# A change to a kernel

A Trainium2 kernel in raw Bass. Each change is traced through the code before it is run; then its result is given, and at the end why.

## The inputs

From the reference program:

~~~python
D_MODEL = 1024
BATCH = 1
SEQ = 512
DEPTH = 2
CTX_LEN = 256
GRID_W = 64
D_MIX = D_MODEL
ML_HEADS = 4
ML_DV = D_MIX // (2 * ML_HEADS)
ML_DK = ML_DV // 2
ML_CHUNK = 64
CONV_W = 5
NA_HEADS = 8
NA_DH = (D_MIX - ML_HEADS * ML_DV) // NA_HEADS
NA_WIN_H = 8
NA_WIN_W = 16
NA_QB = 16
NA_BAND_W = 2 * NA_WIN_W
ROPE_BASE = 10000.0
PEER_HEADS = 8
PEER_NKEYS = 128
PEER_EXPERTS = PEER_NKEYS * PEER_NKEYS
PEER_TOPK = 16
PEER_DKEY = 256
PEER_TB = 128
N_MOD = 6
ML_QK_W = 2 * ML_HEADS * ML_DK
ML_V_W = ML_HEADS * ML_DV
ML_G_W = 4 * ML_HEADS
NA_W = NA_HEADS * NA_DH
D_IN = ML_QK_W + 2 * ML_V_W + ML_G_W + 3 * NA_W
DEEPNORM_ALPHA = (2.0 * DEPTH) ** 0.25
DEEPNORM_BETA = (8.0 * DEPTH) ** -0.25
LN_EPS = 1e-5
kernel_name = 'hybrid_mlstm_natten_peer_dit'
_drawn_inputs = setup_inputs
def setup_inputs(seed: int = 0) -> dict:
    key = jax.random.key(seed)
    ks = jax.random.split(key, 20)
    f32 = jnp.float32
    def nrm(k, shape, scale):
        return scale * jax.random.normal(k, shape, f32)
    L = DEPTH
    gate_base = jnp.repeat(jnp.array([0.0, 3.0, 0.0, 3.0], f32), ML_HEADS)
    return {
        'x': nrm(ks[0], (BATCH, SEQ, D_MODEL), 1.0),
        'c': nrm(ks[1], (BATCH, D_MODEL), 1.0),
        'ctx': nrm(ks[2], (BATCH, CTX_LEN, D_MODEL), 1.0),
        'c_ctx': nrm(ks[3], (D_MODEL,), 1.0),
        'ada_w': nrm(ks[4], (L, D_MODEL, N_MOD * D_MODEL), D_MODEL ** -0.5),
        'ada_b': nrm(ks[5], (L, N_MOD * D_MODEL), 0.02),
        'w_in': nrm(ks[6], (L, D_MODEL, D_IN), D_MODEL ** -0.5),
        'b_gate': gate_base + nrm(ks[7], (L, ML_G_W), 0.1),
        'conv_w': nrm(ks[8], (L, CONV_W, ML_QK_W), CONV_W ** -0.5),
        'ml_norm_w': 1.0 + nrm(ks[9], (L, ML_V_W), 0.1),
        'na_rpb': nrm(ks[10], (L, NA_HEADS, 2 * NA_WIN_H - 1, 2 * NA_WIN_W - 1), 0.1),
        'w_out': nrm(ks[11], (L, D_MIX, D_MODEL), DEEPNORM_BETA * D_MIX ** -0.5),
        'ln1_w': 1.0 + nrm(ks[12], (L, D_MODEL), 0.1),
        'ln1_b': nrm(ks[13], (L, D_MODEL), 0.02),
        'peer_wq': nrm(ks[14], (L, D_MODEL, PEER_HEADS * PEER_DKEY), D_MODEL ** -0.5),
        'peer_keys': nrm(ks[15], (L, PEER_HEADS, 2, PEER_NKEYS, PEER_DKEY // 2), (PEER_DKEY // 2) ** -0.5),
        'peer_up': nrm(ks[16], (L, PEER_EXPERTS, D_MODEL), D_MODEL ** -0.5),
        'peer_down': nrm(ks[17], (L, PEER_EXPERTS, D_MODEL), DEEPNORM_BETA),
        'ln2_w': 1.0 + nrm(ks[18], (L, D_MODEL), 0.1),
        'ln2_b': nrm(ks[19], (L, D_MODEL), 0.02),
    }
def setup_inputs(seed=0):
    import zlib
    import numpy as np
    out = dict(_drawn_inputs(seed))
    spreads = {}
    factors = {'na_rpb': 4.967}
    for name, (base, spread) in spreads.items():
        noise = np.random.default_rng([zlib.crc32(name.encode()), seed]).standard_normal(out[name].shape)
        drawn = base * np.exp(spread * noise) if base else spread * noise
        out[name] = jnp.asarray(drawn.astype(out[name].dtype))
    for name, factor in factors.items():
        out[name] = (out[name] * factor).astype(out[name].dtype)
    return out
~~~

## The kernel

This version passes the check below. Parts that the changes do not touch are left out, as marked.

~~~python
import itertools
from contextlib import ExitStack
import numpy as np
import concourse.bass as bass
from concourse import mybir
F32 = mybir.dt.float32
U32 = mybir.dt.uint32
BF16 = mybir.dt.bfloat16
ALU = mybir.AluOpType
ACT = mybir.ActivationFunctionType
AX = mybir.AxisListType
P = 128
D = 1024
KD = D // P
L = 2
CTX, SEQ = 256, 512
NT, NCT = (CTX + SEQ) // P, CTX // P
T = CTX + SEQ
GRID_W = 64
ROWS = SEQ // GRID_W
MLH, DV, DK = 4, 128, 64
NAH, DH = 8, 64
QB, BAND, WIN = 16, 32, 16
NBAND = GRID_W // QB
BAND_LO = [min(max(b * QB - WIN // 2, 0), GRID_W - BAND) for b in range(NBAND)]
LOC = ROWS * BAND
# ... lines 27 to 35 left out
MASKED = -1.0e30
# ... lines 37 to 45 left out
ADA_STRIDE = KD + 1
def ada_vectors(i):
    return [(2 * i + g // 2, g % 2) for g in range(4)]
def ada_after_job(n):
    m = n - ADA_FIRST_JOB
    group, k = 1 + m // ADA_STRIDE, m % ADA_STRIDE
# ... lines 52 to 55 left out
C_ID, C_ROT, C_TRI, C_IOTA, C_KEEP, C_MASK, C_COS, C_SIN, C_END = 0, 128, 256, 512, 528, 528, 1552, 2064, 2576
def shape_constants():
# ... lines 58 to 68 left out
    for b in range(NBAND):
# ... lines 70 to 73 left out
        c[:, C_MASK + b * LOC:C_MASK + (b + 1) * LOC] = np.tile(np.where(ok, 0.0, MASKED), (1, ROWS))
# ... lines 75 to 81 left out
    def __init__(self, eng, sem, token=None):
        self.eng, self.sem, self.token, self.n = eng, sem, token, 0
# ... lines 84 to 158 left out
    at, kept = {}, {}
# ... lines 160 to 202 left out
JOB_SLOTS = 4
# ... lines 204 to 229 left out
    count, out = {"v": 0, "a": 0}, []
# ... lines 231 to 234 left out
def build(nc, xin, cT, consts, ada_w, ada_b, w_in, wg, bg, convw, ml_norm_w, bias, w_out, ln1, wqT, keysT,
          updown, ln2, mod_d, negm_d, out):
    with ExitStack() as ctx:
# ... lines 238 to 240 left out
        CN = sb("CN", [P, C_KEEP])
# ... lines 242 to 249 left out
        ident = CN[:, C_ID:C_ID + P]
        rot = CN[:, C_ROT:C_ROT + P]
        iota = CN[:, C_IOTA:C_IOTA + TOPK]
        class Region:
            def __init__(self, at=0):
                self.at = at
            def __call__(self, *shape):
                n = int(np.prod(shape))
                v = arena[:, self.at:self.at + n]
                self.at += n
                assert self.at <= ARENA_W, self.at
                if len(shape) == 2:
                    return v.rearrange("p (a b) -> p a b", a=shape[0])
                if len(shape) == 3:
                    return v.rearrange("p (a b c) -> p a b c", a=shape[0], b=shape[1])
                if len(shape) == 4:
                    return v.rearrange("p (a b c d) -> p a b c d", a=shape[0], b=shape[1], c=shape[2])
                return v
# ... lines 268 to 283 left out
        sigo = r(NT, 512)
# ... lines 285 to 356 left out
        def nq_grid(l, c):
            v = nqx[:, c, :] if l else nq[:, c, CTX:T]
            return v.rearrange("p (b r c) -> p r b c", b=NBAND, r=ROWS)
# ... lines 360 to 364 left out
        def head_tiles(at):
            r = Region(at)
            return [r(NT, 512), r(NT * MLH, 2), r(NT * MLH), r(2, 6), r(4, 2), r(2, 2), r(512), r(NT * MLH)], r.at
# ... lines 368 to 370 left out
        negm = [[Region(mixT_end)(MLH, T), Region(vband_at)(MLH, T)], [Region(wv1_at)(MLH, T), Region(lines_at)(MLH, T)]]
        decay = [[negm[0][0], Region(early_heads_end)(MLH, T)], negm[1]]
        wd_at = lines_at
        small_of = []
        for at in (vband_at + MLH * T, line_at[5]):
            r = Region(at)
            small_of.append([r(2, 2, STATES), r(2, 2, STATES - 1), r(2, NT, MLH)])
        kw_of = [Region(vband_at)(2, STATES, MLH, DK), Region(states_end)(2, STATES, MLH, DK)]
        assert states_end + 2 * STATES * MLH * DK <= line_at[1]
        vlat_at = ARENA_W - 512 - ADA_GROUP - (NT - NCT) * 512
        qe_at = vlat_at + (NT - NCT) * 512
        qe_of = [[Region(qe_at)(2, STATES * P), Region(qe_at + 2 * STATES * P)(2, STATES * P)],
                 [Region(wv1_at + MLH * T)(2, SEQ), Region(sigo_at)(2, SEQ)]]
        biasb_at = proj_top
        assert early_heads_end + MLH * T <= vlat_at and wv1_at == biasb_at
        bias_at = [heads_top, heads_top + 4 * LOC, heads_top + 8 * LOC, biasb_at, biasb_at + 4 * LOC, vml_at, vml_at + 4 * LOC, vml_at + 8 * LOC]
        biasb = [Region(at)(4, LOC) for at in bias_at]
        assert heads_top + 12 * LOC <= wtok_at + KD * 512 and vml_at + 12 * LOC <= sigo_at
        r = Region(biasb_at + 8 * LOC)
        probT = [r(512) for _ in range(JOB_SLOTS - 1)] + [Region(ARENA_W - 512)(512)]
        nmax = r(JOB_SLOTS)
        rsum = r(JOB_SLOTS)
        rinv = r(JOB_SLOTS)
        no_bias_at = r.at
        no_bias = r(CTX)
        assert r.at <= qe_at and heads_top + KD * D >= lines_at
        def bias_group(n):
            return (0, 3) if n < 3 else (1, 2) if n < 5 else (2, 3)
        def bias_row(n, head):
            at = bias_at[n] + head * LOC
# ... lines 401 to 408 stand in the diff
        wk = r(2 * PH, KD, NKEY)
        wk_heads = wk.rearrange("p (h f) k n -> p h f k n", f=2)
        sc2r, sh2r = r(D), r(D)
        uTs = r(KD, P)
        u_next = r(D)
        assert r.at <= mixer_top
# ... lines 415 to 417 left out
        assert vml_at + NCT * MLH * (DV + 1) <= ahead_scores_at and ahead_scores_at + PH * 2 * NKEY <= sigo_at + NCT * 512
# ... lines 419 to 442 left out
        assert r.at <= heads_top
# ... lines 444 to 446 left out
        assert r.at <= wd_at + KEEP_LOW
# ... lines 448 to 472 left out
        ps = [psum[:, i, :] for i in range(8)]
        sems = {}
        def sem(name):
            if name not in sems:
                sems[name] = ctx.enter_context(nc.semaphore(name))
            return sems[name]
# ... lines 479 to 486 left out
        def clear_scope(e, scope, ch):
            for name, x in sems.items():
                if name.startswith(scope):
                    ins = e.sem_clear(x)
            ch.link(ins)
# ... lines 492 to 503 left out
        def _(e):
            e.dma_start(sT[:], cT).then_inc(sem("c_loaded"), 16)
            for g in range(4):
                e.dma_start(adab0[32 * g:32 * g + 32, :], bias_of[0, 0, g:g + 1, :].to_broadcast([32, 512])).then_inc(sem("adab0_loaded"), 16)
            for n in range(KD // 2):
                e.dma_start(adaw[:, n], ada_w[0].rearrange("(k p) n -> p k n", p=P)[:, 2 * n:2 * n + 2, 0:ADA_GROUP]).then_inc(sem(f"adaw_loaded{n}"), 16)
            e.dma_start(CN[:], consts[:, 0:C_KEEP]).then_inc(sem("const_loaded"), 16)
# ... lines 511 to 514 left out
            for l in range(L):
                jobs = proj_jobs(l)
                t0 = 0 if l < L - 1 else NCT
                nwrow = heads_of[l][6]
# ... lines 519 to 531 left out
                e.dma_start(cosr, consts[:, C_COS:C_COS + SEQ]).then_inc(sem("mixer.rotary_loaded"), 16)
                e.dma_start(sinr, consts[:, C_SIN:C_SIN + SEQ]).then_inc(sem("mixer.rotary_loaded"), 16)
# ... lines 534 to 548 left out
                def load_negm(d):
                    for o in range(2):
                        e.dma_start(negm[l][d][:, 2 * o:2 * o + 2, :], negm_d[l, d:d + 1, o:MLH:2, :].to_broadcast([P, 2, T])).then_inc(sem(f"mixer.negm_loaded{d}"), 16)
                def load_pairs(d):
                    parts = [(0, NCT * P, T)] if l else ([(0, P, T)] if d == 0 else [(0, 0, P), (1, NCT * P, T)])
                    for s, a, b in parts:
                        for o in range(2):
                            e.dma_start(qe_of[l][d][o * DK:(o + 1) * DK, :, s * P:s * P + b - a],
                                        negm_d[l, d:d + 1, o:MLH:2, a:b].to_broadcast([DK, 2, b - a])).then_inc(sem(f"mixer.pairs_loaded{d}"), 16)
# ... lines 558 to 586 left out
                if l == 0:
# ... lines 588 to 591 left out
                    e.wait_ge(sem("mixer.proj_mm"), last_job(jobs, "K"))
                    load_negm(0)
                    e.wait_ge(sem("mixer.proj_mm"), last_job(jobs, "V"))
                    load_tok(2)
                    e.wait_ge(sem("mod_row"), ADA_GROUPS)
# ... lines 597 to 614 stand in the diff
                    e.wait_ge(sem("mixer.state_kept"), 2 * STATES)
# ... lines 616 to 622 stand in the diff
                load_wo()
                meet(e, "sp")
                cnd = 1
                if l == 0:
                    e.wait_ge(sem("mod_stored"), 64 * len(STORED_GROUPS))
                def mod_row(dst, cnd, v, name):
                    e.dma_start(dst, mod_d[l, cnd:cnd + 1, v * D:(v + 1) * D].to_broadcast([P, D])).then_inc(sem(name), 16)
# ... lines 630 to 633 left out
                e.dma_start(ln1r[:].rearrange("p a b -> p (a b)"), ln1[l:l + 1, :].to_broadcast([P, 2 * D])).then_inc(sem("experts.row1_loaded"), 16)
# ... lines 635 to 645 left out
                e.dma_start(ln2r[:].rearrange("p a b -> p (a b)"), ln2[l:l + 1, :].to_broadcast([P, 2 * D])).then_inc(sem("experts.row2_loaded"), 16)
# ... lines 647 to 657 left out
        def _(e):
            def ada_columns(l, rows):
                for cb in range(4):
                    mm = e.transpose(ps[7][:, cb * P:(cb + 1) * P], rows[:, cb * P:(cb + 1) * P], ident)
                mm.then_inc(sem("modcol_t"), 1)
            def ada_slice(group, k):
                m = (group - 1) * KD + k
                e.wait_ge(sem(f"adak_loaded{m % 2}"), 16 * (m // 2 + 1))
                if k == 0:
                    e.wait_ge(sem("mod_row"), group)
                    e.wait_ge(sem("modcol_kept"), (group - 1) // ADA_PER_LAYER + 1)
# ... lines 669 to 684 left out
            for l in range(L):
                q_ctx = l < L - 1
                t0 = 0 if q_ctx else NCT
# ... lines 688 to 691 left out
                def tile_scores(t):
                    s = len(s_no)
                    s_no.append(t)
                    if s >= 2:
                        e.wait_ge(sem("mixer.w_ready"), s - 1)
# ... lines 697 to 702 left out
                def turn_k(t):
                    x = len(k_no)
                    k_no.append(t)
                    if l == 0:
                        if x == 0:
                            e.wait_ge(sem("mod_row"), ADA_GROUPS)
                        if x >= 1:
                            e.wait_ge(sem("mixer.k_ready"), x)
                    elif x >= 2:
                        e.wait_ge(sem("mixer.k_ready"), x - 1)
# ... lines 713 to 727 left out
                def state(x):
                    n, c = x // 2, x % 2
                    if x == 0:
                        for w in "va":
                            e.wait_ge(sem(f"mixer.proj_evac_{w}"), sum(j[3] == w for j in jobs))
                        e.wait_ge(sem("mixer.k_ready"), NT)
# ... lines 734 to 822 left out
                def head_sums(g):
                    j, c = t0 + g // 2, g % 2
                    if c == 0:
                        e.wait_ge(sem("mixer.w_ready"), g // 2 + 1)
                    if g == 0:
                        e.wait_ge(sem("mixer.state_kept"), 2 * STATES)
                        e.wait_ge(sem("mixer.q_ready"), 2)
                    if g >= 2:
                        e.wait_ge(sem("mixer.h_done"), 2 * g - 2)
# ... lines 832 to 841 left out
                def scores(p):
# ... lines 843 to 846 left out
                    if b < NBAND:
                        for rows, bank in heads:
                            kb = nk[rows, c, CTX:T].rearrange("p (r w) -> p r w", w=GRID_W)[:, :, BAND_LO[b]:BAND_LO[b] + BAND]
                            e.matmul(bank[:, 0:LOC], nq_block(l, rows, c, b), kb, start=True, stop=True)
                    for rows, bank in heads:
                        mm = e.matmul(bank[:, LOC:512], nq_block(l, rows, c, b), nk[rows, c, 0:CTX], start=True, stop=True)
                    mm.then_inc(sem("mixer.s_att"), 1)
                for g in range(2 * (NT - t0)):
                    head_sums(g)
                    if g == 2:
                        e.wait_ge(sem("mixer.w_ready"), NT - t0)
                        scores(0)
                        scores(1)
                def bank_for(item):
                    s = items.index(item)
                    if s >= 2:
                        kind, i = items[s - 2]
                        e.wait_ge(sem("mixer.pT_ready" if kind == "job" else "mixer.mlT_evac"), i + 1)
                    return ps[4 + s % 2]
                def turn(n):
                    e.wait_ge(sem("mixer.p_ready"), n + 1)
                    if n == 0:
                        e.wait_ge(sem("mixer.bands_placed"), 16 * BAND_DMAS)
                        e.wait_ge(sem("mixer.h_done"), MLH * (NT - t0) - 2)
                    if n == 2:
                        e.wait_ge(sem("mixer.h_done"), MLH * (NT - t0))
                    bank = bank_for(("job", n))
                    for a in range(0 if pairs[n // 2][0] < NBAND else 2, 4):
                        mm = e.transpose(bank[:, a * P:(a + 1) * P], prob[:, n % JOB_SLOTS, a * P:(a + 1) * P], ident)
                    mm.then_inc(sem("mixer.pT_mm"), 1)
                def values(p):
# ... lines 878 to 881 left out
                    first = 0 if b < NBAND else 2
                    for a in range(first, 4):
                        vt = 2 * b + a if a < 2 else 2 * NBAND + a - 2
                        for o in (0, DH):
                            mm = e.matmul(ps[OUT_BANK[p % 2]][o:o + DH, 0:P], vband[:, vt, c * P + o:c * P + o + DH],
                                          probT[(2 * p + o // DH) % JOB_SLOTS][:, a * P:(a + 1) * P], start=(a == first), stop=(a == 3))
                    mm.then_inc(sem("mixer.o_mm"), 1)
                def turn_mlstm(k):
                    e.wait_ge(sem("mixer.mlout"), k + 1)
                    bank = bank_for(("tile", k))
                    for h in range(MLH):
                        mm = e.transpose(bank[:, h * P:(h + 1) * P], H[:, t0 + k, h * P:(h + 1) * P], ident)
                    mm.then_inc(sem("mixer.mlT"), 1)
                for p in range(len(pairs) + 2):
# ... lines 896 to 902 left out
                    k = mlstm_tile_at(p, 2, NT - t0)
# ... lines 904 to 906 left out
                nt = NT - t0
# ... lines 908 to 1079 left out
        def _(e):
            ch = Chain(e, sem("act_chain"))
# ... lines 1082 to 1085 left out
            for l in range(L):
                q_ctx = l < L - 1
                t0 = 0 if q_ctx else NCT
# ... lines 1089 to 1126 left out
                for n, (kind, i, part, ev) in enumerate(jobs):
# ... lines 1128 to 1143 left out
                    if kind == "T":
                        cnd = 1 if part == "x" else 0
                        ins = e.activation(u_cols(l, i, tc.start, tc.stop), bank[:, 0:width], ACT.Identity, scale=mod_scalar(l, SC1, i, cnd),
                                           bias=mod_scalar(l, SH1, i, cnd))
# ... lines 1148 to 1174 left out
                    if kind == "G" and i == 1 and part == "c":
# ... lines 1176 to 1178 left out
                        e.activation(lnl, lnl, ACT.Ln, bias=1.0).then_inc(sem("mixer.ln_done"), 1)
# ... lines 1180 to 1204 left out
                if l:
                    e.wait_ge(sem("ahead.kept"), PIECES * len(SECTIONS))
                    for t in range(NCT, NT):
                        ins = e.activation(sigo[:, t, :], sigo[:, t, :], ACT.Sigmoid)
                    ins.then_inc(sem("mixer.gated"), 1)
                pairs, items = attention_pairs(l), turn_items(l)
                def first_key(n):
                    return 0 if pairs[n // 2][0] < NBAND else LOC
                def keep_probT(n):
# ... lines 1214 to 1216 left out
                    if n >= JOB_SLOTS:
                        e.wait_ge(sem("mixer.o_mm"), n // 2 - 1)
                    bank, a0 = ps[4 + items.index(("job", n)) % 2], first_key(n)
                    e.activation(probT[n % JOB_SLOTS][:, a0:512], bank[:, a0:512], ACT.Copy).then_inc(sem("mixer.pT_ready"), 1)
                def exponent(n):
                    if n % 2 == 0:
                        e.wait_ge(sem("mixer.nmax_ready"), n // 2 + 1)
                    if n >= JOB_SLOTS:
                        e.wait_ge(sem("mixer.pT_mm"), n - JOB_SLOTS + 1)
                    s, a0 = n % JOB_SLOTS, first_key(n)
                    e.activation(prob[:, s, a0:512], ps[s][:, a0:512], ACT.Exp, bias=nmax[:, s:s + 1], scale=1.0 if a0 else -1.0,
                                 accum_out=rsum[:, s:s + 1]).then_inc(sem("mixer.p_exp"), 1)
                H, stat, rstd = heads_of[l][0:3]
                shifts = heads_of[l][7]
                def head_roots(t):
                    if t == t0:
                        e.wait_ge(sem("eps_set"), 1)
                    e.wait_ge(sem("mixer.h_done"), MLH * (t - t0 + 1))
                    e.activation(rstd[:, t * MLH:(t + 1) * MLH], stat[:, t * MLH:(t + 1) * MLH, 1], ACT.Sqrt, bias=epsc[:, 0:1]).then_inc(sem("mixer.hsd"), 1)
                def head_norm(t):
                    e.wait_ge(sem("mixer.shift_ready"), t - t0 + 1)
                    for h in range(MLH):
                        n, w = t * MLH + h, H[:, t, h * DV:(h + 1) * DV]
                        ins = e.activation(w, w, ACT.Identity, scale=rstd[:, n:n + 1], bias=shifts[:, n:n + 1])
                    ins.then_inc(sem("mixer.normed"), 1)
                for t in range(t0, NT):
                    if t == NT - 1:
                        exponent(0)
                        exponent(1)
                    head_roots(t)
                    if t > t0:
                        head_norm(t - 1)
                head_norm(NT - 1)
                for p in range(len(pairs) + 1):
                    if 1 <= p < len(pairs):
                        exponent(2 * p)
                        exponent(2 * p + 1)
                    if p >= 1:
                        keep_probT(2 * p - 2)
                        keep_probT(2 * p - 1)
                    k = mlstm_tile_at(p, 2, NT - t0)
                    if k is not None:
                        t = t0 + k
                        e.wait_ge(sem("mixer.mlT"), k + 1)
                        bank = ps[4 + items.index(("tile", k)) % 2]
                        e.activation(mixT[:, mix_at(l, t), 0:MLH, :], bank.rearrange("p (h t) -> p h t", h=MLH), ACT.Copy).then_inc(sem("mixer.mlT_evac"), 1)
                meet(e, "act")
                nt = NT - t0
                def root_first(m):
                    e.wait_ge(sem("experts.var1"), m + 1)
                    e.activation(sd[:, 0:1], mv[:, 1:2], ACT.Sqrt, bias=epsc[:, 0:1]).then_inc(sem("experts.sd1"), 1)
# ... lines 1268 to 1283 left out
                def root(t):
                    e.wait_ge(sem("experts.var2"), t + 1)
                    e.sem_inc(sem("act_token"), 1)
                    e.activation(sd2[:, 0:1], mv2[:, 1:2], ACT.Sqrt, bias=epsc[:, 0:1]).then_inc(sem("experts.sd2"), 1)
                def make_diag(un, k, own_slot):
# ... lines 1289 to 1293 left out
                    e.activation(diag[:, k % DIAGS, :], ident, ACT.Copy, scale=weights[:, k:k + 1]).then_inc(sem("experts.diag_ready"), 1)
# ... lines 1295 to 1299 left out
                def keep_x(k):
                    e.wait_ge(sem("ahead.turned"), k + 1)
                    e.activation(uTx[:, k, :], ps[4 + k % 2][:], ACT.Identity, scale=mod_scalar(l + 1, SC1, k, 1),
                                 bias=mod_scalar(l + 1, SH1, k, 1)).then_inc(sem("ahead.u_kept"), 1)
# ... lines 1304 to 1422 left out
        def _(e):
            e.memset(epsc[:], EPS).then_inc(sem("eps_set"), 1)
            meet(e, "pool")
            for l in range(L):
                q_ctx = l < L - 1
                if l == 0:
                    for group in range(1, ADA_GROUPS):
                        al, i = group // ADA_PER_LAYER, group % ADA_PER_LAYER
                        if group >= 2:
                            e.wait_ge(sem("mod_row"), group)
                        for g in range(4):
                            e.dma_start(adab1[32 * g:32 * g + 32, :], bias_of[al, i, g:g + 1, :].to_broadcast([32, 512])).then_inc(sem("adab1_loaded"), 16)
                        for k in range(KD):
                            m = (group - 1) * KD + k
# ... lines 1437 to 1439 left out
                        if i:
                            e.wait_ge(sem("mod_row"), group + 1)
# ... lines 1442 to 1444 left out
                t0 = 0 if q_ctx else NCT
                nt = NT - t0
                jobs = proj_jobs(l)
                if l:
                    e.wait_ge(sem("mixer.ends_kept"), 1)
                    for p in range(2):
# ... lines 1451 to 1483 stand in the diff
                                         bass.IndirectOffsetOnAxis(ap=idx16[:, k:k + 1], axis=0)).then_inc(sem(f"rows{k % RING}"), 16)
                for k in range(TOPK):
                    if k % RING == 0:
                        e.wait_ge(sem("experts.idx_ready"), k // RING + 1)
                    if k < MIX_SLOTS:
                        turned = min(2 * (k + 1) - t0, nt)
# ... lines 1490 to 1507 left out
        def _(e):
            ch = Chain(e, sem("dve_chain"))
# ... lines 1510 to 1514 left out
            ch.link(e.memset(one_sc2[64:P, :], 0.0))
            def ada_row(group, dst, bias_row):
                i = group % ADA_PER_LAYER
                if SC1 // 2 == i or SC2 // 2 == i:
                    one = one_sc1 if SC1 // 2 == i else one_sc2
                    ins = e.scalar_tensor_tensor(out=dst, in0=ps[7][:], scalar=one[:, 0:1], in1=bias_row, op0=ALU.add, op1=ALU.add)
                else:
                    ins = e.tensor_tensor(dst, ps[7][:], bias_row, ALU.add)
# ... lines 1523 to 1531 left out
            for l in range(L):
                q_ctx = l < L - 1
                t0 = 0 if q_ctx else NCT
# ... lines 1535 to 1558 left out
                def gates():
# ... lines 1560 to 1563 left out
                    for g, F, nM, back in ((gF, eF, nMf, False), (gB, eB, nMb, True)):
# ... lines 1565 to 1575 left out
                        e.tensor_scalar(nM, cum, -1.0, None, ALU.mult).then_inc(sem("mixer.negm_ready"), 1)
# ... lines 1577 to 1597 left out
                def apply(x):
# ... lines 1599 to 1606 left out
                    ins.then_inc(sem("mixer.w_ready"), 1)
                def weigh_k(x):
# ... lines 1609 to 1619 left out
                    ins.then_inc(sem("mixer.k_ready"), 1)
                def scale_q(d):
                    e.wait_ge(sem("mixer.pairs_ready"), d + 1)
                    w = qe_of[l][d]
                    parts = [(0, NCT * P, T)] if l else ([(0, P, T)] if d == 0 else [(0, 0, P), (1, NCT * P, T)])
                    for s, a, b in parts:
                        v = w[:, :, s * P:s * P + b - a]
                        ins = e.scalar_tensor_tensor(out=v, in0=mlqk[:, 0:2, a:b], scalar=DK ** -0.5, in1=v, op0=ALU.mult, op1=ALU.mult)
                    ins.then_inc(sem("mixer.q_ready"), 1)
# ... lines 1629 to 1641 left out
                for n, (kind, i, part, ev) in enumerate(jobs):
                    if l == 0:
                        group = ada_closed_after(n - 1)
                        if group is not None:
                            e.wait_ge(sem("adab1_loaded"), 64 * group)
                            e.wait_ge(sem("adak_mm"), KD * group)
                            if group >= 2:
                                e.wait_ge(sem("mod_stored"), 64 * sum(x < group for x in STORED_GROUPS))
# ... lines 1650 to 1680 left out
                    if l == 0 and kind == "B":
# ... lines 1682 to 1689 left out
                        if b == 4:
                            weigh_k(4)
                            apply(3)
                            scale_q(0)
                        if b == 5:
# ... lines 1695 to 1697 left out
                            scale_q(1)
                    if l and kind == "B" and i == 1:
                        for x in range(4):
                            weigh_k(x)
                        apply(0)
# ... lines 1703 to 1708 stand in the diff
                    width = SEQ if part == "x" else CTX
                    tc = slice(CTX, T) if part == "x" else slice(0, CTX)
                    if kind == "B" or (kind == "V" and l == 0):
                        e.wait_ge(sem("mixer.rope_done"), 4)
                    e.wait_ge(sem("mixer.proj_mm"), n + 1)
                    if kind == "T":
                        cnd = 1 if part == "x" else 0
                        ins = e.tensor_scalar(u_cols(l, i, tc.start, tc.stop), bank[:, 0:width], mod_scalar(l, SC1, i, cnd), mod_scalar(l, SH1, i, cnd), ALU.mult, ALU.add)
                    elif kind == "X":
                        ins = e.tensor_copy(gcol, bank[:, 0:4 * NT * 8])
                    elif kind == "R":
# ... lines 1720 to 1723 left out
                        e.tensor_tensor(straight, ysil_of(l, i), cosr, ALU.mult)
                        ch.link(e.tensor_tensor(turned, bank[:], sinr, ALU.mult))
                        ch.link(e.tensor_tensor(mlqk[:, i, CTX:T], straight, turned, ALU.add))
# ... lines 1727 to 1729 left out
                    elif kind == "Q":
                        if part == "x":
                            ins = e.tensor_scalar(nq_grid(l, i), bank[:, :].rearrange("p (r b c) -> p r b c", r=ROWS, b=NBAND), DH ** -0.5, None, ALU.mult)
                        else:
                            ins = e.tensor_scalar(nq[:, i, 0:CTX], bank[:, 0:CTX], DH ** -0.5, None, ALU.mult)
                    elif kind == "K":
                        ins = e.tensor_copy(nk[:, i, tc], bank[:, 0:width])
                    elif kind == "V":
                        ins = e.tensor_copy(vml[:, i, :, 0:DV], bank[:, :].rearrange("p (h d) -> p h d", h=MLH))
                    else:
                        ins = e.tensor_copy(vlat[:, i - NCT, :] if i >= NCT else vband[:, 2 * NBAND + i, :], bank[:])
# ... lines 1741 to 1754 stand in the diff
                    at = 4 + h
                    e.wait_ge(sem("mixer.num_ready"), 2 * g + 2)
                    o = (2 * NT + j) * 8 + h
                    dn = psum[:, at:at + 2, DV:2 * DV + 2:DV + 1]
                    for x in range(2):
                        ins = e.scalar_tensor_tensor(out=den[:, 2 + x, :], in0=psum[:, at + x, DV:2 * DV + 2:DV + 1], scalar=-1.0,
                                                     in1=gcol[:, o + x:o + x + NT * 8 + 5:NT * 8 + 4], op0=ALU.mult, op1=ALU.max)
                    ch.link(ins)
                    ch.link(e.tensor_tensor(den[:, 0:2, :], dn, den[:, 2:4, :], ALU.max))
                    ch.link(e.reciprocal(rden[:], den[:, 0:2, :]))
                    rows = [H[:, j, (h + x) * DV:(h + x + 1) * DV] for x in range(2)]
                    for x in range(2):
                        ins = e.tensor_scalar(rows[x], psum[:, at + x, 0:DV], rden[:, x, 0:1], None, ALU.mult)
                    ch.link(ins)
                    for x in range(2):
                        ins = e.scalar_tensor_tensor(out=rows[x], in0=psum[:, at + x, DV + 1:2 * DV + 1], scalar=rden[:, x, 1:2], in1=rows[x], op0=ALU.mult, op1=ALU.add)
                    ch.link(ins)
                    for x in range(2):
                        ins = e.bn_stats(bns[:, x, :], rows[x])
                    ch.link(ins)
                    for x in range(2):
                        e.bn_aggr(stat[:, j * MLH + h + x, :], bns[:, x, :]).then_inc(sem("mixer.h_done"), 1)
                pairs = attention_pairs(l)
                def find_max(p):
                    b, c = pairs[p]
# ... lines 1780 to 1786 stand in the diff
                    else:
                        ins = e.tensor_reduce(nmax[:, at:at + 2], psum[:, at:at + 2, LOC:512], AX.X, ALU.max, negate=True)
                    ins.then_inc(sem("mixer.nmax_ready"), 1)
                def shift(t):
                    e.wait_ge(sem("mixer.hsd"), t - t0 + 1)
                    r = rstd[:, t * MLH:(t + 1) * MLH]
                    ch.link(e.reciprocal(r, r))
                    e.scalar_tensor_tensor(out=shifts[:, t * MLH:(t + 1) * MLH], in0=stat[:, t * MLH:(t + 1) * MLH, 0], scalar=-1.0, in1=r,
                                           op0=ALU.mult, op1=ALU.mult).then_inc(sem("mixer.shift_ready"), 1)
                def normalise(n):
                    s, a0 = n % JOB_SLOTS, 0 if pairs[n // 2][0] < NBAND else LOC
                    e.wait_ge(sem("mixer.p_exp"), n + 1)
                    ch.link(e.reciprocal(rinv[:, s:s + 1], rsum[:, s:s + 1]))
                    e.tensor_scalar(prob[:, s, a0:512], prob[:, s, a0:512], rinv[:, s:s + 1], None, ALU.mult).then_inc(sem("mixer.p_ready"), 1)
                def keep_values(p):
# ... lines 1802 to 1804 left out
                    if b < NBAND:
                        dst = mixT[:, mix_at(l, NCT):mix_at(l, NCT) + NT - NCT, 4 + c, :].rearrange("p t (r w) -> p t r w", w=GRID_W)[:, :, :, b * QB:(b + 1) * QB]
                        src = src.rearrange("p (t r c) -> p t r c", t=NT - NCT, c=QB)
                    else:
                        dst = mixT[:, mix_at(l, b - NBAND), 4 + c, :]
                    e.tensor_copy(dst, src).then_inc(sem("mixer.o_att"), 1)
                groups = 2 * (NT - t0)
                for g in range(groups):
# ... lines 1813 to 1816 left out
                    if g >= 3 and g % 2 == 1:
                        shift(t0 + (g - 3) // 2)
                    if g == groups - 2:
                        e.wait_ge(sem("mixer.bands_placed"), 16 * BAND_DMAS)
                        e.wait_ge(sem("mixer.num_ready"), MLH * (NT - t0))
                        ch.link(e.memset(no_bias, 0.0))
                        find_max(0)
                for p in range(1, len(pairs) + 3):
                    if p < len(pairs):
                        find_max(p)
                    if p == 1:
                        shift(NT - 1)
                    if 2 <= p <= len(pairs):
                        normalise(2 * p - 2)
                        normalise(2 * p - 1)
                    if p >= 3:
                        keep_values(p - 3)
                meet(e, "dve")
                if l < L - 1:
                    clear_scope(e, "mixer.", ch)
                def residual_read(m):
# ... lines 1838 to 1844 left out
                    for hf in range(2):
                        c = slice(hf * 512, (hf + 1) * 512)
                        ins = e.tensor_tensor(w[:, c], ps[2 * (m % 2) + hf][:], g1r[:, cond_of[t], c], ALU.mult)
                    ins.then_inc(sem("experts.y_read"), 1)
                def residual_rest(m):
# ... lines 1850 to 1852 left out
                    ch.link(e.scalar_tensor_tensor(out=w, in0=X[:, t, :], scalar=ALPHA, in1=w, op0=ALU.mult, op1=ALU.add))
                    e.bn_stats(lns[:, 0, :], w[:, 0:512])
                    ch.link(e.bn_stats(lns[:, 1, :], w[:, 512:D]))
                    e.bn_aggr(mv, lns.rearrange("p a b -> p (a b)")).then_inc(sem("experts.var1"), 1)
                    e.wait_ge(sem("experts.var1"), m + 1)
                    ch.link(e.scalar_tensor_tensor(out=w, in0=w, scalar=mv[:, 0:1], in1=ln1r[:, 0, :], op0=ALU.subtract, op1=ALU.mult))
                    e.wait_ge(sem("experts.sd1"), m + 1)
                    ch.link(e.reciprocal(sd[:, 1:2], sd[:, 0:1]))
                    ch.link(e.scalar_tensor_tensor(out=X[:, t, :], in0=w, scalar=sd[:, 1:2], in1=ln1r[:, 1, :], op0=ALU.mult, op1=ALU.add))
# ... lines 1862 to 1864 left out
                if True:
                    nt = NT - t0
# ... lines 1867 to 1928 left out
                    def stage_index(slot, half):
                        e.tensor_copy(idx16[:, 8 * half:8 * half + 8], eidx_all[:, bass.ds(slot * UN + 8 * half, 8)]).then_inc(sem("experts.idx_ready"), 1)
# ... lines 1931 to 1938 left out
                    def early_dots():
                        lc.restart()
                        lc.link(e.tensor_copy(u, u_next))
                        for k in range(EARLY):
                            e.wait_ge(sem(f"rows{k}"), 32 * u_before + 16)
                            e.tensor_tensor_reduce(ring[k].bitcast(BF16)[:, 0:D], ring[k][:, 0:D], u, 1.0, 0.0, ALU.mult, ALU.add, dots[:, k:k + 1]).then_inc(sem("experts.dot_done"), 1)
                    def dot(un, k):
                        e.wait_ge(sem(f"rows{k % RING}"), un * 32 + (32 * u_before + 16 * (k // RING + 1)))
                        e.wait_ge(sem("experts.dot_done"), un * TOPK + (k - 1))
                        e.tensor_tensor_reduce(prod[:, k % 2, :], ring[k % RING][:, 0:D], u, 1.0, 0.0, ALU.mult, ALU.add, dots[:, k:k + 1]).then_inc(sem("experts.dot_done"), 1)
# ... lines 1949 to 1981 left out
                    def modulate(t, changed):
# ... lines 1983 to 1988 left out
                        e.tensor_tensor(u_next, u_next, sh2r, ALU.add).then_inc(sem("experts.u_ready"), 1)
# ... lines 1990 to 2057 left out
                    e.tensor_tensor(u_next, u_next, sh2r, ALU.add).then_inc(sem("experts.u_ready"), 1)
# ... lines 2059 to 2121 left out
~~~

## The check

Each version is built for the chip and then run in the instruction-level simulator with its race detector on. The run must end, and the outputs must be finite and agree with the reference within bounds. A version can fail by a data race, a semaphore race, a deadlock, NaN or inf, wrong values, a read of memory that it has not written, or a refusal by the build. The simulator fills memory that was never written with NaN and refuses most reads of bytes that still belong to an earlier tile. The race detector takes semaphore waits and drains, with what follows from them, as order. Queue order serves between TensorE's matmuls and transposes, except in the row-tile case below; on another engine it does not order a compute instruction's write after an earlier compute instruction's read, whatever the distance. It also counts as data races, when nothing orders them, two engines on one PSUM bank and 32-partition quadrant, reads included; two matmuls from different row tiles of one tiling mode into one bank and quadrant; and two Pool instructions in which different Q7 cores both read or both write the same 16 partitions, the cores being counted from each operand's start partition. A wait on an engine's compute instruction covers its earlier compute instructions. Most reads of SBUF or PSUM bytes last written under another tensor's name are refused, padding included.

## Change 1, to the kernel above

~~~diff
--- before.py
+++ after.py
@@ -401,8 +401,7 @@
             v = arena[:, at:at + LOC]
             return bass.AP(v.tensor, v.offset, [v.ap[0], [no_bias_at - at, 2], [1, LOC]])
         prob = Region()(JOB_SLOTS, 512)
-        masks = Region(JOB_SLOTS * 512)(NBAND, LOC)
-        assert JOB_SLOTS * 512 + NBAND * LOC <= 4 * T
+        assert JOB_SLOTS * 512 <= 4 * T
         assert proj_top + ADA_GROUP <= vlat_at and vlat_at + (NT - NCT) * 512 <= ARENA_W - 512 - ADA_GROUP
         vlat = Region(vlat_at)(NT - NCT, 512)
         r = Region()
@@ -597,18 +596,15 @@
                     e.wait_ge(sem("adak_mm"), KD * (ADA_GROUPS - 1))
                     load_pairs(0)
                     load_pairs(1)
-                def load_bias(n):
-                    e.dma_start(biasb[n], bias[l, n // 2][:, 4 * (n % 2):4 * (n % 2) + 4, :]).then_inc(sem(f"mixer.bias_loaded{bias_group(n)[0]}"), 16)
+                def load_masks(n):
+                    at = C_MASK + (n // 2) * LOC
+                    e.dma_start(biasb[n], consts[:, at:at + LOC].unsqueeze(1).to_broadcast([P, 4, LOC])).then_inc(sem(f"mixer.masks_loaded{bias_group(n)[0]}"), 16)
                 def load_wo():
                     e.dma_start(wo[:], w_out[l].rearrange("(k p) n -> p k n", p=P)).then_inc(sem("experts.wo_loaded"), 16)
                 e.wait_ge(sem("mixer.proj_mm"), len(jobs))
                 for n in range(3):
-                    load_bias(n)
+                    load_masks(n)
                 e.dma_start(nwrow, ml_norm_w[l:l + 1, :].to_broadcast([P, 512])).then_inc(sem("mixer.nw_loaded"), 16)
-                e.wait_ge(sem("mixer.k_ready"), NT)
-                e.wait_ge(sem("mixer.w_ready"), NT - t0)
-                e.wait_ge(sem("mixer.q_ready"), 2)
-                e.dma_start(masks.rearrange("p a b -> p (a b)"), consts[:, C_MASK:C_MASK + NBAND * LOC]).then_inc(sem("mixer.masks_loaded"), 16)
                 if l == 0:
                     e.wait_ge(sem("mixer.proj_evac_v"), sum(j[3] == "v" for j in jobs))
                     e.wait_ge(sem("mixer.proj_evac_a"), sum(j[3] == "a" for j in jobs))
@@ -616,7 +612,7 @@
                     place_bands(vlat)
                 e.wait_ge(sem("mixer.num_ready"), MLH * (NT - t0))
                 for n in range(3, 2 * NBAND):
-                    load_bias(n)
+                    load_masks(n)
                 e.wait_ge(sem("mixer.nmax_ready"), 6)
                 if l == 0:
                     e.wait_ge(sem("mixer.mlT"), NT)
@@ -1451,33 +1447,32 @@
                         for d in range(2):
                             mask_args(e, l, d, t0 + 2 * p).then_inc(sem(f"mixer.arg_ready{d}"), 1)
                 H, nwrow = heads_of[l][0], heads_of[l][6]
-                def add_masks(n):
-                    e.wait_ge(sem(f"mixer.bias_loaded{bias_group(n)[0]}"), 16 * bias_group(n)[1])
-                    for q in range(4):
-                        ins = e.tensor_tensor(biasb[n][:, q, :], biasb[n][:, q, :], masks[:, n // 2, :], ALU.add)
-                    ins.then_inc(sem("mixer.bias_ready"), 1)
+                def add_bias(n):
+                    group, size = bias_group(n)
+                    e.wait_ge(sem(f"mixer.masks_loaded{group}"), 16 * size)
+                    e.dma_start(biasb[n], bias[l, n // 2][:, 4 * (n % 2):4 * (n % 2) + 4, :], accum_op=ALU.add).then_inc(sem(f"mixer.bias_added{group}"), 16)
                 def gate_heads(t):
                     e.wait_ge(sem("mixer.normed"), t - t0 + 1)
                     if t == t0:
-                        e.wait_ge(sem("mixer.bias_ready"), 3)
+                        e.wait_ge(sem("mixer.gates_scaled"), 1)
                     e.tensor_tensor(H[:, t, :], H[:, t, :], sigo[:, t, :], ALU.mult).then_inc(sem("mixer.mlout"), 1)
+                for n in range(3):
+                    add_bias(n)
                 e.wait_ge(sem("mixer.nw_loaded"), 16)
                 if l:
                     e.wait_ge(sem("mixer.gated"), 1)
                 else:
                     e.wait_ge(sem("mixer.proj_evac_a"), sum(j[3] == "a" for j in jobs))
                 for t in range(t0, NT):
-                    e.tensor_tensor(sigo[:, t, :], sigo[:, t, :], nwrow, ALU.mult)
-                e.wait_ge(sem("mixer.masks_loaded"), 16)
-                for n in range(3):
-                    add_masks(n)
+                    ins = e.tensor_tensor(sigo[:, t, :], sigo[:, t, :], nwrow, ALU.mult)
+                ins.then_inc(sem("mixer.gates_scaled"), 1)
                 for t in range(t0, NT - 1):
                     gate_heads(t)
                 for n in range(3, 5):
-                    add_masks(n)
+                    add_bias(n)
                 gate_heads(NT - 1)
                 for n in range(5, 2 * NBAND):
-                    add_masks(n)
+                    add_bias(n)
                 meet(e, "pool")
                 def gather(k):
                     e.indirect_dma_start(ring[k % RING], None, updown,
@@ -1703,6 +1698,7 @@
                         apply(1)
                         weigh_k(4)
                         apply(2)
+                        scale_q(0)
                     if ev != "v":
                         continue
                     bank = ps[job_bank(jobs, l, n)]
@@ -1741,14 +1737,13 @@
                     ins.then_inc(sem("mixer.proj_evac_v"), 1)
                 e.memset(vml[:, :, :, DV:DV + 1].rearrange("p a b c -> p (a b) c"), 1.0).then_inc(sem("mixer.ones_set"), 1)
                 if l:
-                    clear_scope(e, "experts.", ch)
-                if l:
                     weigh_k(5)
+                    scale_q(1)
                     apply(3)
                 for x in range(2 * STATES):
                     keep_state(x)
-                    if l and x in (5, 7):
-                        scale_q((x - 5) // 2)
+                if l:
+                    clear_scope(e, "experts.", ch)
                 H, stat, rstd, bns, den, rden, _, shifts = heads_of[l]
                 def head_rows(g):
                     j, h = t0 + g // 2, 2 * (g % 2)
@@ -1780,7 +1775,8 @@
                     half, at = 2 * b + c // 2, 2 * (p % 2)
                     e.wait_ge(sem("mixer.s_att"), p + 1)
                     if b < NBAND:
-                        e.wait_ge(sem("mixer.bias_ready"), half + 1)
+                        group, size = bias_group(half)
+                        e.wait_ge(sem(f"mixer.bias_added{group}"), 16 * size)
                         for x in range(2):
                             both = ps[at + x].rearrange("p (s n) -> p s n", s=2)
                             ins = e.tensor_tensor_reduce(both, both, bias_row(half, 2 * (c % 2) + x), -1.0, -LOWEST, ALU.add, ALU.min, nmax[:, at + x:at + x + 1])
~~~

### Trace

**Step 1. Hunks in diff order.**
- Arena: `masks` (floats 2048 to 3071) disappears; `prob` at 0 to 2047 stays. The assert shrinks.
- SP, first part: `load_bias` becomes `load_masks`, from `consts` into `biasb[n]`, semaphores `mixer.masks_loaded0..2`. The old mask DMA goes, with waits on `k_ready` NT, `w_ready` NT-t0, `q_ready` 2.
- SP, second part: halves 3 to 7 use `load_masks`.
- Pool: `add_masks` becomes `add_bias`, an accumulating DMA, semaphores `mixer.bias_added0..2`. `gates_scaled` is new. `gate_heads(t0)` waits on it.
- DVE, layer 1: `scale_q(0)` moves into the hook at job B, i == 1. `scale_q(1)` moves before `apply(3)`. The clear of "experts." moves after the `keep_state` loop.
- DVE `find_max`: waits on `bias_added{group}` instead of `bias_ready`.

**Step 2. Shapes and bounds of the mask load.** LOC = 8*32 = 256. For n = 0, `at` = 528, columns 528 to 783. For n = 3, n//2 = 1, 784 to 1039. For n = 7, 1296 to 1551, just below C_COS = 1552. The source is [P,256] made [P,1,256] and repeated to [P,4,256]; the destination `biasb[n]` is [P,4,256]. A DMA source may repeat; each destination element is named once. The old code added `masks[:, n // 2, :]` to each of four rows, so the mask selection is the same.

**Step 3. Is the accumulating DMA legal?** `e.dma_start(biasb[n], bias[...], accum_op=ALU.add)` is issued from Pool. The Trainium skill's DMA page ties per-element accumulate to SWDGE, the GpSimd path, so the engine is right. The destination is SBUF, not PSUM. The old elementwise add took the same bias and mask operands, and no cast appears. Values are -1e30 or 0 plus bias, added in the other order, which gives the same sum.

**Step 4. Does anything touch `biasb[n]` during the read-modify-write?** The same page warns that an accumulate must not overlap another access of its bytes. Group 0 has halves 0, 1, 2: three SP DMAs bring `masks_loaded0` to 48, and `add_bias(0)` waits `16 * size` = 48. Group 1 has 3 and 4: the wait is 32 of 32. Group 2 has 5, 6, 7: 48 of 48. Every wait is for the total, so no partial completions can satisfy it. The three accumulates of a group write different regions. `bias_added` totals are 48, 32, 48, and DVE waits exactly these. At pair p = 0, half = 0 and the wait is 48; half 3 asks 32 on group 1; half 7 asks 48 on group 2. All eight regions are complete before `bias_row` reads.

**Step 5. Can Pool and SP block each other?** SP loads halves 0 to 2 after `proj_mm` reaches `len(jobs)`, with nothing from Pool's `add_bias` needed. Pool then adds them, scales `sigo`, and gates t0 to NT-2. Halves 3 to 7 load after `num_ready` = MLH*(NT-t0). PE's printed waits for `head_sums` are `w_ready`, `state_kept`, `q_ready` and `h_done`, none from `add_bias`. `find_max(0)` stands at g == groups-2 and needs only group 0. ACT reaches `exponent(0)` at t = NT-1, before normalising tile NT-2; its nmax needs group 0, already issued by Pool before gating. No cycle is found. Group 1 follows `gate_heads(NT-2)`, whose `normed` needs only that exponent and the heads. `gate_heads(NT-1)` stands between groups 1 and 2. It needs `head_norm(NT-1)`, hence `shift(NT-1)` at DVE p = 1, after `find_max(1)` in group 0. That closes too.

**Step 6. Pool's own read after write on `sigo`.** Previously `bias_ready` 3 covered the scaling. Now the last scaling carries `gates_scaled`, and `gate_heads(t0)` waits for 1. This wait covers the earlier scalings, and later tiles follow it.

**Step 7. What did the three removed SP waits protect besides `masks`?** In layer 0 the next writer is `place_bands(vlat)`, into the band area, where `negm[0][1]`, `small_of[0]` and `kw_of[0]` live. The retained wait is `e.wait_ge(sem("mixer.state_kept"), 2 * STATES)`. The DVE code calls `keep_state` for all 2*STATES after its job loop, and `weigh_k(4)`, `apply(3)`, `scale_q(0)`, `scale_q(1)` all stand in that loop. A wait on the last keep covers them. PE `state` waits `k_ready` NT before its first product, so those reads also finish first. The bodies of `keep_state` and the b == 5 lines are left out, but the order of calls agrees. In layer 1 no `place_bands` follows here; the next SP write waits for `num_ready`, whose producers waited `state_kept` and `q_ready`.

**Step 8. Does `prob` lose an ordering?** It overlays 2048 of the 4*T = 3072 floats used for ML queries and keys. ACT writes it after `nmax_ready`. DVE `find_max` waits `s_att`, and PE issues `scores(0)` after `w_ready` NT-t0 and the earlier transposes and score matmuls. Query reads by `scale_q` precede on DVE. The deleted mask reads need no successor.

**Step 9. `scale_q(0)` in the layer 1 hook.** It waits `pairs_ready` 1, reads query rows 0:2 over 256 to 767, and rewrites `qe_of[1][0]` at wv1_at + 3072. Does it see finished rotary rows? The hook precedes the `rope_done` wait of that job. The DVE rotary writes are chained with `ch.link`, and `apply(0)` already consumed PE scores made from these rows. The exact PE wait is left out. The other destination, sigo_at, holds two tiles of 512; layer 1 gates use tiles 2 to 5, so nothing overlaps.

**Step 10. Could waiting for pairs earlier close a cycle?** This would need ACT or SP to withhold `pairs_ready` until DVE evacuates that B job or runs `weigh_k(5)`, `apply(3)` or `keep_state`. SP's layer 1 pair loads are not in the printed l == 0 branch, and no such load is printed after the full `proj_mm` wait. They therefore lie in the omitted part before it. ACT's pair exponentials are omitted as well. The printed lines show no cycle, yet do not exclude one. For `scale_q(1)` after `weigh_k(5)`, all DVE evacuations are done, and only `apply(3)` and the keeps remain.

**Step 11. Moved clear of "experts."** Can an increment of layer 1 come before it? The first printed one is `load_wo`, after `nmax_ready` 6. DVE issues `find_max` after the clear, and `ch.link(ins)` ties the clear into the chain. Row loads stand after `meet`. Layer 0 waiters lie further back than before, so moving the clear later only strengthens that side.

**Step 12. Clearing the new mixer names.** The Pool and SP blocks create them before the DVE block calls `clear_scope(e, "mixer.", ch)`. Pool's waits on `masks_loaded` and `gates_scaled` precede its `meet`; DVE itself waited for every `bias_added` total. Layer 1 starts from zero. Two more semaphore names are used; the total cannot be formed from the printed part.

**Step 13. Weighing.** No printed line yields a fault. The riskiest new access is the accumulating write over `biasb[n]`; it is closed before by `e.wait_ge(sem(f"mixer.masks_loaded{group}"), 16 * size)` and after by the `bias_added` wait in `find_max`. The main remaining doubt is a hang at the earlier `scale_q(0)`, if the omitted ACT order produces pairs late. The forecast is a pass.

Verdict before the run: it passes the check (chance of passing: 77 in 100).

### Result

The version failed with a semaphore race.

~~~text
SemaphoreRace: Pool (I-20399) drains, which waits for semaphore $236 mixer.bias_added0 to reach 96, the software DGE's count for the DMAs it queued on it, but the semaphore is at 48 after being decremented or cleared without a dma_reset: on hardware Pool is still waiting (dma_reset the semaphore before clearing it).
~~~

## Trying a fix

The message counts one semaphore over two layers. Group 0 holds halves 0, 1 and 2, so `add_bias` queues three Pool DMAs of 16 each on `mixer.bias_added0`: 48 in layer 0 and 48 in layer 1, and the software DGE's own count is 96. Between the layers DVE runs `clear_scope(e, "mixer.", ch)`, which matches the name and puts only the semaphore back to 0. Layer 1 brings it to 48, and Pool's drain waits for 96. The new `then_inc` in `add_bias` set this off; the old one stood on a compute instruction. `bias_added1` and `bias_added2` have the same slip, with 64 and 96. A repair must keep software DGE counts uncleared. Names outside the cleared prefixes with totals over layers supply that, as the printed `rows{k % RING}` does; a reset would add another ordered step.

~~~diff
--- before.py
+++ after.py
@@ -1451,5 +1451,5 @@
                     group, size = bias_group(n)
                     e.wait_ge(sem(f"mixer.masks_loaded{group}"), 16 * size)
-                    e.dma_start(biasb[n], bias[l, n // 2][:, 4 * (n % 2):4 * (n % 2) + 4, :], accum_op=ALU.add).then_inc(sem(f"mixer.bias_added{group}"), 16)
+                    e.dma_start(biasb[n], bias[l, n // 2][:, 4 * (n % 2):4 * (n % 2) + 4, :], accum_op=ALU.add).then_inc(sem(f"bias_added{group}"), 16)
                 def gate_heads(t):
                     e.wait_ge(sem("mixer.normed"), t - t0 + 1)
@@ -1777,5 +1777,5 @@
                     if b < NBAND:
                         group, size = bias_group(half)
-                        e.wait_ge(sem(f"mixer.bias_added{group}"), 16 * size)
+                        e.wait_ge(sem(f"bias_added{group}"), 16 * size * (l + 1))
                         for x in range(2):
                             both = ps[at + x].rearrange("p (s n) -> p s n", s=2)
~~~

The three names no longer start with "mixer." or "experts.", so neither printed clear touches them. DVE waits for 48, 32, 48 in layer 0 and 96, 64, 96 in layer 1, each the full total by then; the waits of layer 0 stand before `meet`, the increments of layer 1 after it. The number of semaphores is unchanged. What remains is a fault hidden behind this one, such as a race of the later clear; layer 1 already reached its accumulates, which speaks for a pass. Chance of passing: 85 in 100.

The patched version passed the check.

The run confirms that the unscoped names with totals over both layers clear the race, and that no second fault of change 1 lies behind it under this check; the patched version was not run on a chip. The patch cures the fault and adds no order. It gives up only the reset of these three counts between layers, so each wait carries the factor `(l + 1)`. The try said that a repair must keep these counts uncleared; that is too strict, since by the message a `dma_reset` of the semaphores before `clear_scope` clears them is the other repair. It was not run.

## Why change 1 failed

The deciding rule comes from the message: a semaphore on which the software DGE has queued DMAs may not be cleared without a `dma_reset` if a later Pool drain waits for the software DGE's count on it, because that count goes on. All layer 0 increments had arrived and DVE had waited for them, so the fault is the missing reset, not a late increment. Before the change `mixer.bias_ready` was raised by Pool's `tensor_tensor`, a compute instruction, so a plain clear was enough. On hardware, by the message, Pool would still be waiting, hence a hang there; no chip run is shown.

The trace in hindsight. Step 12 went wrong. It took `clear_scope(e, "mixer.", ch)` as safe because DVE had waited for every `bias_added` total, and said "Layer 1 starts from zero". That covers the semaphore's value but not the issuing queue's count. Step 3 saw that accumulation puts the DMA on the software path, yet never asked what that path requires of its semaphore. Step 13 carried the error on: "No printed line yields a fault" is false, and the two waits it cites guard only the data.

The printed code held a clue. Pool's other printed DMAs signal `adab1_loaded` and `rows{k % RING}`, names outside the scopes cleared, and DVE's waits on the row semaphores carry running totals such as `32 * u_before + 16`. The printed DMAs that signalled a `mixer.` semaphore before the change were issued from SP.

Steps 4 and 6 hold: the data are ordered before and after each accumulate, and the gates are scaled before they are read. The doubt of step 10, a hang at the earlier `scale_q(0)`, did not come true: the patched version keeps that call where the change put it, and passed.

To carry over. For any DMA issued from Pool, also one that takes over work from a compute instruction, check whether its completion semaphore is cleared or decremented between rounds. A plain clear without `dma_reset` leaves the software DGE's count behind, even when every increment has arrived and been waited for.
